# A change to a kernel

A Trainium2 kernel in raw Bass. Each change is traced through the code before it is run; then its result is given, and at the end why.

## The inputs

From the reference program:

~~~python
D_MODEL = 2048
BATCH = 1
SEQ = 256
DEPTH = 2
CHUNK = 64
Q_BLOCK = 128
N_MIXERS = 2
RMS_EPS = 1e-6
NEG_INF = -1e30
MLA_HEADS = 16
MLA_Q_RANK = 512
MLA_KV_RANK = 512
MLA_NOPE = 128
MLA_ROPE = 64
MLA_V = 128
MLA_QK = MLA_NOPE + MLA_ROPE
MLA_IN = MLA_Q_RANK + MLA_KV_RANK + MLA_ROPE
ROPE_THETA = 10000.0
FOX_HEADS = 16
FOX_HEAD_DIM = D_MODEL // FOX_HEADS
FOX_IN = 4 * D_MODEL + FOX_HEADS
PEER_HEADS = 8
PEER_N_KEYS = 128
PEER_N_EXPERTS = PEER_N_KEYS * PEER_N_KEYS
PEER_D_KEY = 256
PEER_D_HALF = PEER_D_KEY // 2
PEER_TOPK = 16
PEER_TOKEN_BLOCK = 128
kernel_name = 'hybrid_mla_fox_peer_streaming_encoder'
_drawn_inputs = setup_inputs
def setup_inputs(seed: int = 0) -> dict:
    key = jax.random.key(seed)
    ks = jax.random.split(key, 24)
    f32 = jnp.float32
    n_a = (DEPTH + N_MIXERS - 1) // N_MIXERS
    n_b = DEPTH // N_MIXERS
    def nrm(k, shape, scale):
        return jax.random.normal(k, shape, f32) * scale
    def gain(k, shape):
        return 1.0 + 0.02 * jax.random.normal(k, shape, f32)
    x = jax.random.normal(ks[0], (BATCH, SEQ, D_MODEL), f32)
    start = jax.random.randint(ks[1], (BATCH, 1), 0, 8 * SEQ, dtype=jnp.int32)
    positions = (start + jnp.arange(SEQ, dtype=jnp.int32)[None, :]).astype(jnp.int32)
    fox_b_f = jnp.linspace(1.0, 6.0, FOX_HEADS, dtype=f32)[None, :] + 0.1 * jax.random.normal(ks[15], (n_b, FOX_HEADS), f32)
    return {
        'x': x,
        'positions': positions,
        'norm_mix_g': gain(ks[2], (DEPTH, D_MODEL)),
        'norm_ffn_g': gain(ks[3], (DEPTH, D_MODEL)),
        'mla_w_in': nrm(ks[4], (n_a, D_MODEL, MLA_IN), D_MODEL ** -0.5),
        'mla_g_qa': gain(ks[5], (n_a, MLA_Q_RANK)),
        'mla_w_qb': nrm(ks[6], (n_a, MLA_Q_RANK, MLA_HEADS * MLA_QK), MLA_Q_RANK ** -0.5),
        'mla_g_kva': gain(ks[7], (n_a, MLA_KV_RANK)),
        'mla_w_kvb': nrm(ks[8], (n_a, MLA_KV_RANK, MLA_HEADS * (MLA_NOPE + MLA_V)), MLA_KV_RANK ** -0.5),
        'mla_g_q': gain(ks[9], (n_a, MLA_QK)),
        'mla_g_k': gain(ks[10], (n_a, MLA_QK)),
        'mla_w_o': nrm(ks[11], (n_a, MLA_HEADS * MLA_V, D_MODEL), (MLA_HEADS * MLA_V) ** -0.5),
        'fox_w_in': nrm(ks[12], (n_b, D_MODEL, FOX_IN), D_MODEL ** -0.5),
        'fox_b_f': fox_b_f,
        'fox_g_q': gain(ks[13], (n_b, FOX_HEAD_DIM)),
        'fox_g_k': gain(ks[14], (n_b, FOX_HEAD_DIM)),
        'fox_w_o': nrm(ks[16], (n_b, D_MODEL, D_MODEL), D_MODEL ** -0.5),
        'peer_w_q': nrm(ks[17], (DEPTH, D_MODEL, PEER_HEADS * PEER_D_KEY), D_MODEL ** -0.5),
        'peer_sub_keys': nrm(ks[18], (DEPTH, 2, PEER_N_KEYS, PEER_D_HALF), PEER_D_HALF ** -0.5),
        'peer_u': nrm(ks[19], (DEPTH, PEER_N_EXPERTS, D_MODEL), D_MODEL ** -0.5),
        'peer_v': nrm(ks[20], (DEPTH, PEER_N_EXPERTS, D_MODEL), PEER_HEADS ** -0.5),
    }
def setup_inputs(seed=0):
    import zlib
    import numpy as np
    out = dict(_drawn_inputs(seed))
    spreads = {}
    factors = {'mla_g_qa': 2.809, 'mla_g_q': 2.806, 'mla_g_k': 2.916, 'fox_g_q': 5.53, 'fox_g_k': 5.787}
    for name, (base, spread) in spreads.items():
        noise = np.random.default_rng([zlib.crc32(name.encode()), seed]).standard_normal(out[name].shape)
        drawn = base * np.exp(spread * noise) if base else spread * noise
        out[name] = jnp.asarray(drawn.astype(out[name].dtype))
    for name, factor in factors.items():
        out[name] = (out[name] * factor).astype(out[name].dtype)
    return out
~~~

## The kernel

This version passes the check below. Parts that the changes do not touch are left out, as marked.

~~~python
from contextlib import ExitStack
import numpy as np
import concourse.bass as bass
from concourse import mybir
ALU = mybir.AluOpType
ACT = mybir.ActivationFunctionType
AX_X = mybir.AxisListType.X
F32 = mybir.dt.float32
I32 = mybir.dt.int32
U32 = mybir.dt.uint32
F32R = mybir.dt.float32r
P = 128
NB = 2
T = NB * P
D = 2048
KC = D // P
TILE = 512
# ... lines 18 to 28 left out
PHEADS, KEYS, TOPK = 8, 128, 16
RING = 4
# ... lines 31 to 40 left out
PQ_TILES = 4
# ... lines 42 to 49 left out
WIDE = 2 * TILE
# ... lines 51 to 58 left out
OUT_BANKS = (3, 5)
# ... lines 60 to 65 left out
        self.sem, self.n = sem, n
# ... lines 67 to 76 left out
        self.eng, self.sem, self.base, self.n = eng, sem, 0, 0
# ... lines 78 to 88 left out
def rows_view(w):
    return w.rearrange("(k p) n -> p k n", p=P)
def hybrid_encoder(nc, x, positions, norm_mix_g, norm_ffn_g, mla_w_in, mla_g_qa, mla_w_qb, mla_g_kva,
                   mla_w_kvb, mla_g_q, mla_g_k, mla_w_o, fox_w_in, fox_b_f, fox_g_q, fox_g_k, fox_w_o,
                   peer_w_q, peer_sub_keys, peer_u, peer_v, inv_freq, out):
    with ExitStack() as ctx:
        def sb(name, shape, dt=F32):
            return ctx.enter_context(nc.sbuf_tensor(name, shape, dt))
# ... lines 97 to 101 left out
        def sem(name):
            return ctx.enter_context(nc.semaphore(name))
        resid = sb("resid", [P, NB, D])
        normed, normed_at = sb_and_place("normed", [P, NB, D])
        normedT, normedT_at = sb_and_place("normedT", [P, KC, T])
# ... lines 107 to 111 left out
        x_high = parts_over("x_high", normedT_at, [KC, T])
        other = parts_over("other", normed_at, [KC, T])
        attn_lows = parts_over("attn_lows", share_at, [KC, T])
        room, room_at = sb_and_place("room", [P, 2 * RING * D])
# ... lines 116 to 151 left out
        scores = share[:, 0:D]
# ... lines 153 to 155 left out
        mask_mla = sb("mask_mla", [P, T])
        decayT = mask_mla
        mask_fox = sb("mask_fox", [P, T])
        upto = sb("upto", [P, T])
        iota = sb("iota", [P, TOPK])
        inv_row = sb("inv_row", [P, HALF])
        pos_i = sb("pos_i", [P, NB], I32)
        pos_f = sb("pos_f", [P, NB])
        trig = sb("trig", [P, 2 * NB * ROPE])
        cos2 = trig[:, 0:NB * ROPE].rearrange("p (b r) -> p b r", b=NB)
        sin2 = trig[:, NB * ROPE:2 * NB * ROPE].rearrange("p (b r) -> p b r", b=NB)
        w_forget = trig[:, :].rearrange("p (k n) -> p k n", k=KC)
        g_qa, g_kva = share[:, 0:Q_RANK], share[:, Q_RANK:Q_RANK + KV_RANK]
# ... lines 169 to 174 stand in the diff
        k_rot = sb("k_rot", [P, NB, ROPE])
        fl = k_rot[:, :, :].rearrange("p b r -> p (b r)")[:, 0:6 * HEADS].rearrange("p (m h) -> p m h", m=6)
        keysT = sb("keysT", [P, 4, KEYS])
        stat = sb("stat", [P, 96])
        n_sum, n_root, n_inv = stat[:, 0:2], stat[:, 2:4], stat[:, 4:6]
# ... lines 180 to 184 left out
        pick = sb("pick", [P, 2, KEYS])
        work = sb("work", [P, 2 * TOPK, TOPK])
        work_flat = work[:, :, :].rearrange("p a b -> p (a b)")
        pick_flat = pick[:, :, :].rearrange("p c n -> p (c n)")
# ... lines 189 to 192 left out
        top_i = sb("top_i", [P, 2, TOPK], U32)
        top_if = sb("top_if", [P, 2, TOPK])
        cand = sb("cand", [P, TOPK * TOPK])
        best = sb("best", [P, TOPK])
        best_pos = sb("best_pos", [P, TOPK], U32)
        pair = sb("pair", [P, 2, TOPK], U32)
        pair_f = sb("pair_f", [P, 2 * TOPK])
        key_f = sb("key_f", [P, 2 * TOPK])
        soft = sb("soft", [P, 4])
        soft_e = sb("soft_e", [P, TOPK])
        gates = sb("gates", [P, 2, TOPK])
        index = sb("index", [P, 2, TOPK], U32)
        dots = sb("dots", [P, RING])
# ... lines 206 to 211 stand in the diff
        def keep(n):
            kept_at[0] += n
            return kept[:, kept_at[0] - n:kept_at[0]]
        past_kT = keep(HEADS * P).rearrange("p (h t) -> p h t", h=HEADS)
        past_v = keep(D)
# ... lines 217 to 222 left out
        assert kept_at[0] <= KC * TILE
        b_scores = (scores_ahead, scores)
# ... lines 225 to 228 left out
        psum = ctx.enter_context(nc.psum_tensor("psum", [P, 8, TILE], F32))
        def gbank(half, b):
            return psum[:, 2 * half + b, :]
# ... lines 232 to 244 left out
        dve_steps, act_steps = sem("dve_steps"), sem("act_steps")
        w_full = [sem(f"w_full{i}") for i in range(2)]
        w_used = [sem(f"w_used{i}") for i in range(2)]
        g_full = [sem(f"g_full{i}") for i in range(2)]
# ... lines 249 to 254 stand in the diff
        unit_high, unit_low, unit_used = sem("unit_high"), sem("unit_low"), sem("unit_used")
        forget_loaded = sem("forget_loaded")
        stage_full = [sem(f"stage_full{r}") for r in range(STAGES)]
        stage_used = sem("stage_used")
# ... lines 259 to 267 left out
        pq_full = [sem(f"pq_full{r}") for r in range(PQ_TILES)]
        axpy_done, queried = sem("axpy_done"), sem("queried")
        ht_full, ht_done, ht_low = sem("ht_full"), sem("ht_done"), sem("ht_low")
# ... lines 271 to 277 left out
        o_added = sem("o_added")
        query_full, query_done, match_full, match_done = (
            sem(n) for n in ("query_full", "query_done", "match_full", "match_done"))
# ... lines 281 to 283 left out
        pick_ready, pick_used = sem("pick_ready"), sem("pick_used")
        best_ready, exp_ready, gate_ready, index_ready = (
            sem(n) for n in ("best_ready", "exp_ready", "gate_ready", "index_ready"))
        u_full = [sem(f"u_full{r}") for r in range(RING)]
        v_full = [sem(f"v_full{r}") for r in range(RING)]
# ... lines 289 to 291 left out
        class Attn:
            def __init__(self, layer, nh, tiles, w0, g0):
# ... lines 294 to 299 left out
                def ev(name, n):
                    return Events(sem(f"{name}{layer}"), n)
# ... lines 302 to 324 left out
        S_IN = 0
        S_O0 = S_IN + 2
# ... lines 327 to 330 left out
        S_O, G_O = (S_O0,), (G_O0,)
# ... lines 332 to 346 left out
        def psum_tile(n):
            m = n + (G_IN if n < S_O0 else G_O0 - S_O0)
            return m % 2, m // 2
# ... lines 350 to 363 left out
        def _(sp):
            def load_tile(half, number, parts):
                sp.wait_ge(w_used[half], number + 1)
                assert len(parts) == 4
                for dst, src in parts:
                    sp.dma_start(dst, src).then_inc(w_full[half], 16)
# ... lines 370 to 373 left out
            def load_gains(p, g):
                sp.dma_start(gain_row, g.broadcast_to([P, D])).then_inc(gains_loaded, 16)
            for b in range(NB):
                sp.dma_start(resid[:, b, :], x[0, b * P:(b + 1) * P, :]).then_inc(x_loaded[b], 16)
            load_gains(0, norm_mix_g[0:1, :])
            def load_quarters(n, i, w, cols, width=TILE, free=False):
                for q in range(4):
                    if not free:
                        if q < 3:
                            sp.wait_ge(unit_used, 3 * (n + 2 * i - 1) + q + 1)
                        else:
                            half, number = psum_tile_before(n, i)
                            sp.wait_ge(g_full[half], 2 * number + 2)
                    sp.dma_start(values(q, width), w[:, 4 * q:4 * q + 4, cols]).then_inc(unit_full[q], 16)
            def all_used(n):
                half, number = psum_tile(n)
                sp.wait_ge(g_full[half], 2 * number + 2)
            def halves_used(n):
                for half in range(2):
                    sp.wait_ge(w_used[half], n // 2 + 1)
            def small_operands():
                count = 0
                for dst, src in (
# ... lines 397 to 403 left out
                    (g_qrope[:, :], mla_g_q[0:1, NOPE:MLA_QK].broadcast_to([P, ROPE])),
                    (g_krope[:, :], mla_g_k[0:1, NOPE:MLA_QK].broadcast_to([P, ROPE])),
                    (g_qa[:, :], mla_g_qa.broadcast_to([P, Q_RANK])),
                    (g_kva[:, :], mla_g_kva.broadcast_to([P, KV_RANK])),
                    (b_f[:, :], fox_b_f.broadcast_to([P, HEADS])),
                    (keys_n[:, :, :], peer_sub_keys.rearrange("l c n d -> n (l c) d")),
                ):
                    sp.dma_start(dst, src).then_inc(small_loaded, 16)
                    count += 1
                assert count == N_SMALL
            w_in = rows_view(mla_w_in[0])
            sp.dma_start(rope_w, w_in[:, :, Q_RANK + KV_RANK:Q_RANK + KV_RANK + ROPE]).then_inc(rope_loaded, 16)
            for t in range(2):
# ... lines 417 to 422 stand in the diff
                for t, (w, n) in enumerate(((w_qb, 2 * MLA_QK), (w_kvb, 2 * (NOPE + VDIM)))):
                    half, number = mla.w(g, t)
                    load_tile(half, number, quarters(half, w, bass.ds(g * n, n), n))
            halves_used(W_PQ0)
            w = rows_view(mla_w_o[0])
            with sp.Fori(0, 2) as i:
                for t in range(2):
# ... lines 430 to 440 stand in the diff
                                 w[:, 4 * q:4 * q + 4, h * 2 * P:(h + 1) * 2 * P]).then_inc(pq_full[r], 16)
            fw = rows_view(fox_w_in[0])
            sp.wait_ge(o_added, 1)
            sp.dma_start(w_forget, fw[:, :, 4 * D:4 * D + HEADS]).then_inc(forget_loaded, 16)
            sp.wait_ge(queried, PHEADS - 2)
            def staged(job, m):
                n = LOADS * job + m
                if n >= STAGES:
                    sp.wait_ge(stage_used, n - STAGES + 1)
                return n % STAGES
            def stage_gain(job, m, g):
                r = staged(job, m)
                sp.dma_start(stage[:, r].rearrange("p c n -> p (c n)"),
                             g.broadcast_to([P, D])).then_inc(stage_full[r], 16)
            def stage_wide(job, m, w, e, c0):
                r = staged(job, m)
                sp.dma_start(wide(r), w[:, 2 * e:2 * e + 2, c0:c0 + WIDE]).then_inc(stage_full[r], 16)
            ow, qw = rows_view(fox_w_o[0]), rows_view(peer_w_q[1])
# ... lines 459 to 470 left out
            for b in range(NB):
                sp.wait_ge(peer_added, NB + b + 1)
                sp.dma_start(out[0, b * P:(b + 1) * P, :], resid[:, b, :]).then_inc(stored, 16)
            sp.wait_ge(stored, 16 * NB)
        @block.gpsimd
        def _(pool):
# ... lines 477 to 503 left out
            def low_parts_looped(n0, tiles):
                with pool.Fori(0, tiles) as i:
                    low_parts([n0 + i])
            u_table, v_table = (a.rearrange("l n d -> (l n) d") for a in (peer_u, peer_v))
            def gather_u(n):
                number, s, r = n // SLOTS, n % SLOTS, n % RING
                if s == 0:
                    pool.wait_ge(index_ready, number + 1)
                if n >= RING:
                    pool.wait_ge(dot_done, n - RING + 1)
                pool.indirect_dma_start(u_ring[:, r, :], None, u_table,
                                        bass.IndirectOffsetOnAxis(index[:, number % 2, s:s + 1], 0)
# ... lines 516 to 521 stand in the diff
                pool.indirect_dma_start(v_ring[:, r, :], None, v_table,
                                        bass.IndirectOffsetOnAxis(index[:, number % 2, s:s + 1], 0)
                                        ).then_inc(v_full[r], 16)
            pool.wait_ge(unit_high, 1)
# ... lines 526 to 530 left out
            low_parts_looped(S_O0, 4)
# ... lines 532 to 539 left out
        def _(pe):
            for s in (*w_used,):
                pe.sem_inc(s, 1)
            def transpose(dst, src, k=P):
                return pe.transpose(dst, src, ident[0:k, 0:k])
# ... lines 545 to 553 stand in the diff
                    last.then_inc(ht_full, 1)
            def norm_transposes(p):
                for b in range(NB):
                    block_transposes(p, b)
                pe.wait_ge(ht_low, 8 * (p // 2 + 1))
            def split_gemm(n, i, width, high, low, chunks_ready=None, steps=()):
                gh, gn = psum_tile_at(n, i)
                for q in range(4):
                    pe.wait_ge(unit_low, 4 * (n + 2 * i) + q + 1)
                    if chunks_ready is not None:
                        pe.wait_ge(attn_low, chunks_ready + q + 1)
                    for b in range(NB):
                        if q == 0:
                            pe.wait_ge(evac[gh], 2 * gn + b + 1)
                        for c in range(4):
                            k = 4 * q + c
                            rows = slice(b * P, (b + 1) * P)
                            dst = gbank(gh, b)[:, 0:width]
                            pe.matmul(dst, high[:, k, rows], w_high[:, k, 0:width], start=k == 0, stop=False)
                            pe.matmul(dst, high[:, k, rows], w_low[:, k, 0:width], start=False, stop=False)
                            last = pe.matmul(dst, low[:, k, rows], w_high[:, k, 0:width],
                                             start=False, stop=k == KC - 1)
                        if q == 3:
                            last.then_inc(g_full[gh], 1)
                        elif b == NB - 1:
                            last.then_inc(unit_used, 1)
                        if steps:
                            steps.pop(0)()
# ... lines 582 to 602 left out
            def latent():
# ... lines 604 to 611 left out
                split_gemm(S_IN + 1, 0, KV_RANK, x_high, other,
                           steps=[lambda: None] * 5 + [lambda: turned(0, 0), lambda: turned(0, 1)])
# ... lines 614 to 629 left out
            def attention(at, g):
# ... lines 631 to 657 left out
                def values(j):
# ... lines 659 to 661 left out
                    if j == 0:
                        for t in range(at.tiles - 2, at.tiles):
                            gh, gn = at.g(g, t)
                            pe.wait_ge(evac[gh], 2 * gn + 4)
# ... lines 666 to 683 left out
            def mla_products(g, t):
                (wh, wn), (gh, gn) = mla.w(g, t), mla.g(g, t)
                n = (2 * MLA_QK, 2 * (NOPE + VDIM))[t]
                def piece(b, ks):
                    if ks[0] == 0:
                        pe.wait_ge(w_full[wh], 64 * (wn + 1))
                        pe.wait_ge(evac[gh], 2 * gn + b + 1)
# ... lines 691 to 693 left out
                    if ks[-1] == RC - 1:
                        last.then_inc(g_full[gh], 1)
                return [lambda b=b, ks=ks: piece(b, ks)
                        for b in range(NB) for ks in (range(0, RC // 2), range(RC // 2, RC))]
            def release(g, t):
                (wh, wn), (gh, gn) = mla.w(g, t), mla.g(g, t)
                pe.wait_ge(g_full[gh], 2 * gn + 2)
                pe.sem_inc(w_used[wh], 1)
            def mla_groups():
# ... lines 703 to 711 left out
                with pe.Fori(0, mla.groups - 1) as g:
# ... lines 713 to 716 left out
                    steps, kv = attention(mla, g), mla_products(g + 1, 1)
                    for i, step in enumerate(steps):
# ... lines 719 to 721 left out
                        run(kv[i:i + 1])
                for kind in range(2):
                    qk_transposes(mla, mla.groups - 1, kind, [])
                release(mla.groups - 1, 1)
# ... lines 726 to 739 stand in the diff
                                     normedT[:, k, :], start=k == 0, stop=k == KC - 1)
                if s % 4 == 3:
                    last.then_inc(query_full, 1)
            def match(h):
                pe.wait_ge(query_full, 2 * h + 2)
                pe.sem_inc(queried, 1)
                pe.wait_ge(query_done, 2 * h + 2)
                pe.wait_ge(match_done, h)
                for b in range(NB):
                    for c in range(2):
                        last = pe.matmul(psum[:, 6 + b, c * KEYS:(c + 1) * KEYS], peer_qT[:, c, b * P:(b + 1) * P],
                                         keysT[:, c, :], start=True, stop=True)
# ... lines 752 to 761 stand in the diff
                    pe.wait_ge(first_copied, 2 * (b + 1))
                    for c in range(2):
# ... lines 764 to 773 stand in the diff
                pe.sem_inc(queried, 1)
                pe.sem_inc(query_full, 2)
                first_matches(1)
            def accumulate(n):
                r, at = n % RING, n % WINDOW
                if at == 0 and n:
                    pe.wait_ge(peer_added, n // WINDOW)
                if n == 0:
                    pe.wait_ge(ht_done, 16)
                pe.wait_ge(diag_ready, n + 1)
                pe.wait_ge(v_full[r], 16 * (n // RING + 1))
                for q in range(PE_BANKS):
                    mm = pe.matmul(psum[:, q, :], diag[:, r, :], v_ring[:, r, q * TILE:(q + 1) * TILE],
                                   start=at == 0, stop=at == WINDOW - 1, skip_group_check=True)
                mm.then_inc(mm_done, 1)
            def b_transposes(b, ffn, quads):
                pe.wait_ge(bn_done, 2 * b + ffn + 1)
                if not ffn and quads[0] == 0:
                    if b == 0:
                        pe.wait_ge(match_done, PHEADS)
# ... lines 794 to 969 left out
        def _(act):
            chain = Chain(act, act_steps)
            for s in evac:
                act.sem_inc(s, 2)
            def square_root(dst, src, width, ready):
                return nc.scalar.activation(dst, src, ACT.Sqrt, bias=EPS, scale=1.0 / width).then_inc(ready, 1)
            def norm(p):
                for b in range(NB):
# ... lines 978 to 984 stand in the diff
                                                    accum_out=n_sum[:, b:b + 1]))
                    chain.settle()
                    square_root(n_root[:, b:b + 1], n_sum[:, b:b + 1], D, norm_root)
                if p % 2:
                    return
                for b in range(NB):
                    if p == 0:
                        high_parts(S_IN, qs=(b,))
                    copy_transposed(p, b)
                    if p == 0 and b == 0:
                        act.wait_ge(rope_loaded, 16)
                        nc.scalar.activation(rope_high[:, :, :], rope_w, ACT.Copy).then_inc(rope_split, 1)
# ... lines 997 to 1004 stand in the diff
                for q in qs:
                    act.wait_ge(unit_full[q], 16 * (n + 1))
                    nc.scalar.activation(quarter(w_high, q, width), values(q, width), ACT.Copy).then_inc(unit_high, 1)
            def out_projection(at):
                at.ot_done.done(act, at.groups - 1, at.ot_done.n - 1)
                for c in range(4):
                    nc.scalar.activation(other[:, 4 * c:4 * c + 4, :], attnT[:, 4 * c:4 * c + 4, :],
                                         ACT.Copy).then_inc(attn_high, 1)
                for t in range(1, 4):
                    high_parts(S_O[at.layer] + t)
            def copy_out(gt, b, dst, n, func=ACT.Copy):
                gh, gn = gt
                act.wait_ge(g_full[gh], 2 * gn + b + 1)
                nc.scalar.activation(dst, gbank(gh, b)[:, 0:n], func).then_inc(evac[gh], 1)
            def latent():
# ... lines 1020 to 1025 left out
                def turned(t):
                    for b in range(NB):
                        act.wait_ge(lat_full, 2 * t + b + 1)
                        nc.scalar.activation((cqT, ckvT)[t][:, :, b * P:(b + 1) * P],
                                             sbank(b)[:, 0:RC * P].rearrange("p (c t) -> p c t", c=RC),
                                             ACT.Copy).then_inc(lat_done, 1)
# ... lines 1032 to 1059 left out
            def attention_steps(at, g, between=None):
# ... lines 1061 to 1069 left out
                def probs_copy(j):
# ... lines 1071 to 1073 left out
                    nc.scalar.activation(probsT[:, j % 2, 0:b + 1, :], pt_bank(j % 2)[:, 0:b + 1, :],
                                         ACT.Copy).then_inc(at.pt_done.sem, 1)
                def out_copy(j):
# ... lines 1077 to 1079 left out
                    nc.scalar.activation(attnT[:, bass.ds(at.nh * g + h, 1), b * P:(b + 1) * P], ot_bank(j % 2).unsqueeze(1),
                                         ACT.Copy).then_inc(at.ot_done.sem, 1)
# ... lines 1082 to 1120 left out
            def slot(n):
# ... lines 1122 to 1124 left out
                if n >= RING:
                    act.wait_ge(axpy_done, n - RING + 1)
# ... lines 1127 to 1130 left out
                chain.step(nc.scalar.activation(acts[:, 1, r:r + 1], acts[:, 0, r:r + 1], ACT.Copy,
                                                scale=gates[:, number % 2, s:s + 1]))
                if n >= RING:
                    act.wait_ge(mm_done, n - RING + 1)
                chain.settle()
                nc.scalar.activation(diag[:, r, :], ident[:, :], ACT.Copy,
                                     scale=acts[:, 1, r:r + 1]).then_inc(diag_ready, 1)
# ... lines 1138 to 1140 left out
                                     accum_out=soft[:, 1:2]).then_inc(exp_ready, 1)
            def copy_first_queries(b):
                for c in range(2):
                    act.wait_ge(first_query, 2 * b + c + 1)
# ... lines 1145 to 1160 stand in the diff
                act.wait_ge(match_full, h)
                nc.scalar.activation(peer_qT[:, c, :], psum[:, 4 + c, 0:T], ACT.Copy).then_inc(query_done, 1)
# ... lines 1163 to 1171 stand in the diff
                else:
                    act.wait_ge(peer_added, b + 1)
                chain.step(nc.scalar.activation(normed[:, b, :], resid[:, b, :], ACT.Square,
                                                accum_out=n_sum[:, b:b + 1]))
                chain.settle()
                square_root(n_root[:, b:b + 1], n_sum[:, b:b + 1], D, bn_root)
            def b_copies(b, ffn, quads):
                for q in quads:
                    act.wait_ge(bt_full, 8 * b + 4 * ffn + q + 1)
                    nc.scalar.activation(b_xT[:, 4 * q:4 * q + 4, :],
                                         psum[:, 3 + q, :].rearrange("p (k t) -> p k t", k=4),
                                         ACT.Copy).then_inc(bt_done, 1)
# ... lines 1184 to 1188 left out
            def in_copy(b, i):
# ... lines 1190 to 1192 left out
                if t < 2:
                    act.wait_ge(qk_full, 2 * (4 * b + 2 * g + t))
                    if b == 1:
                        act.wait_ge(index_ready, 2 * PHEADS)
                    nc.scalar.activation(b_raw[b], src, ACT.Copy).then_inc(in_evac, 1)
                elif t == 2:
# ... lines 1199 to 1202 left out
                    nc.scalar.activation(dst, src, ACT.Copy).then_inc(in_evac, 1)
# ... lines 1204 to 1209 left out
            def qk_copy(b, g, kind, half):
# ... lines 1211 to 1217 left out
                nc.scalar.activation(dst, psum[:, 6, :].rearrange("p (h t) -> p h t", h=4), ACT.Copy,
                                     scale=g_cols[:, 2 + kind:3 + kind]).then_inc(qk_copied, 1)
# ... lines 1220 to 1225 left out
            def probs_copy(b, h):
# ... lines 1227 to 1231 left out
                nc.scalar.activation(b_probsT[:, 0:b + 1, :],
                                     psum[:, 7, 0:(1 + b) * P].rearrange("p (k t) -> p k t", k=b + 1),
                                     ACT.Copy).then_inc(pt_done, 1)
            def out_copy(b, h):
                act.wait_ge(ot_full, HEADS * b + h + 1)
                nc.scalar.activation(b_attnT[:, h, :], psum[:, 7, T:T + P], ACT.Copy).then_inc(ot_done, 1)
            def pq_copy(b, half):
                act.wait_ge(stage_used, pq_summed(b, half))
                act.wait_ge(pqt_full, 4 * b + 2 * half)
                nc.scalar.activation(b_v, psum[:, 3:5, :].rearrange("p k n -> p (k n)"), ACT.Copy).then_inc(pq_evac, 1)
            def pq_turned(b, i):
# ... lines 1243 to 1245 left out
                nc.scalar.activation(b_qT[:, 0:4, :], psum[:, 5, :].rearrange("p (h t) -> p h t", h=4),
                                     ACT.Copy).then_inc(pqt_done, 1)
            def pq_scores(b, i):
                act.wait_ge(score_full, 4 * b + i + 1)
                nc.scalar.activation(b_scores[b][:, i * TILE:(i + 1) * TILE], psum[:, 6, :], ACT.Copy).then_inc(score_done, 1)
# ... lines 1251 to 1308 left out
            nc.scalar.activation(raw_v[0:ROPE, 0, T:2 * T], psum[0:ROPE, 6, 0:T], ACT.Copy).then_inc(rope_out, 1)
            act.wait_ge(keys_full, 1)
            nc.scalar.activation(keysT[:, :, :], psum[:, 7, :].rearrange("p (m n) -> p m n", m=4),
                                 ACT.Copy).then_inc(keys_done, 1)
            act.wait_ge(rope_turned, 1)
            nc.scalar.activation(raw_v[:, :, 0:ROPE], psum[:, 6, T:T + 2 * ROPE].rearrange("p (b r) -> p b r", b=NB),
                                 ACT.Copy).then_inc(rope_done, 1)
# ... lines 1316 to 1325 left out
        def _(dve):
# ... lines 1327 to 1332 left out
            def angles():
# ... lines 1334 to 1350 left out
                step(V.scalar_tensor_tensor(out=ang[:, 1], in0=ang[:, 0], scalar=-1.0, in1=ang[:, 0],
                                            op0=ALU.mult, op1=ALU.max))
                chain.settle()
                V.tensor_scalar(ang[:, 1], ang[:, 1], -1.0, TWO_PI / 4, ALU.mult, ALU.add).then_inc(angles_ready, 1)
                step(V.tensor_scalar(g_cols[:, 0:1], g_cols[:, 0:1], MLA_QK ** -0.5, None, ALU.mult))
                step(V.tensor_scalar(g_cols[:, 2:3], g_cols[:, 2:3], HD ** -0.5, None, ALU.mult))
                step(V.tensor_scalar(g_qrope[:, :], g_qrope[:, :], MLA_QK ** -0.5, None, ALU.mult))
                dve.wait_ge(trig_ready, 1)
                step(V.tensor_scalar(sin2[:, :, 0:HALF], ang[:, 2], -1.0, None, ALU.mult))
                step(V.tensor_copy(sin2[:, :, HALF:ROPE], ang[:, 2]))
                step(V.tensor_copy(cos2[:, :, 0:HALF], ang[:, 3]))
# ... lines 1362 to 1368 stand in the diff
                    dve.wait_ge(gains_loaded, 16 * (p + 1))
                    V.scalar_tensor_tensor(out=normed[:, b, :], in0=resid[:, b, :], scalar=n_inv[:, b:b + 1],
                                           in1=gain_row, op0=ALU.mult, op1=ALU.mult).then_inc(norm_done, 1)
                if p % 2 == 0:
                    dve.wait_ge(ht_full, 8 * (p + 1))
                    for b in range(NB):
                        for q in range(4):
                            dve.wait_ge(ht_done, 8 * p + 4 * b + q + 1)
                            chunks, rows = slice(4 * q, 4 * q + 4), slice(b * P, (b + 1) * P)
                            V.tensor_tensor(other[:, chunks, rows],
                                            psum[:, 4 * b + q, :].rearrange("p (k t) -> p k t", k=4),
                                            x_high[:, chunks, rows], ALU.subtract).then_inc(ht_low, 1)
# ... lines 1381 to 1390 left out
            def latent():
# ... lines 1392 to 1401 left out
                for t, (raw, g) in enumerate(((raw_q, g_qa), (raw_k, g_kva))):
                    for b in range(NB):
                        dve.wait_ge(evac[(G_IN + t) % 2], 2 * ((G_IN + t) // 2) + b + 3)
# ... lines 1405 to 1409 left out
                    for b in range(NB):
                        V.scalar_tensor_tensor(out=(qn, kn)[t][:, b, :], in0=raw[:, b, :],
                                               scalar=l_inv[:, 2 * t + b:2 * t + b + 1], in1=g[:, :],
                                               op0=ALU.mult, op1=ALU.mult).then_inc(lat_norm, 1)
            def head_norms(at, g, kind, part=None):
# ... lines 1415 to 1418 left out
                gh, gn = at.g(g, kind)
                for b in range(NB if part != 1 else 0):
                    dve.wait_ge(evac[gh], 2 * gn + b + 3)
# ... lines 1422 to 1444 left out
                for b in range(NB):
                    def per_head(n):
                        return inv[:, b * nh:(b + 1) * nh].unsqueeze(2).broadcast_to([P, nh, n])
                    if at.fox:
                        V.tensor_tensor(dst[:, b, :].rearrange("p (h d) -> p h d", h=nh),
                                        raw[:, b, :].rearrange("p (h d) -> p h d", h=nh), per_head(P),
                                        ALU.mult).then_inc(at.qk_norm.sem, 1)
# ... lines 1452 to 1462 left out
                    else:
                        src = raw[:, b, :].rearrange("p (h d) -> p h d", h=nh)
                        step(V.tensor_tensor(nope, src[:, :, 0:NOPE], per_head(NOPE), ALU.mult))
                        V.tensor_tensor(rope, k_rot[:, b, :].unsqueeze(1).broadcast_to([P, nh, ROPE]),
                                        per_head(ROPE), ALU.mult).then_inc(at.qk_norm.sem, 1)
            def attention(at, g, between=None):
                nj = len(at.jobs)
                mask = mask_fox if at.fox else mask_mla
                def mask_and_max(j):
# ... lines 1472 to 1476 left out
                    V.tensor_tensor_reduce(masked[:, j % 2, 0:n], sbank(j % 2)[:, 0:n], mask[:, T - n:T], 1.0,
                                           LOWEST, ALU.add, ALU.max, row_max[:, j:j + 1]).then_inc(at.masked.sem, 1)
                    at.masked.done(dve, g, j)
                    V.tensor_scalar(neg_max[:, j:j + 1], row_max[:, j:j + 1], -1.0, None,
                                    ALU.mult).then_inc(at.negated.sem, 1)
                def finish(j):
# ... lines 1483 to 1488 left out
                    if at.fox:
                        if j == 0:
                            gh, gn = at.g(g, 3)
                            dve.wait_ge(evac[gh], 2 * gn + 4)
# ... lines 1493 to 1523 left out
            def add_projection(at):
                for c in range(4):
                    dve.wait_ge(attn_high, 4 * at.layer + c + 1)
# ... lines 1527 to 1543 stand in the diff
                if number < PHEADS:
                    src = pick
                else:
                    src = (scores, scores_ahead, scores)[number // PHEADS - 1][:, h * 2 * KEYS:(h + 1) * 2 * KEYS]
                    src = src.rearrange("p (c n) -> p c n", c=2)
                if part == 0:
                    if number < PHEADS:
                        dve.wait_ge(pick_ready, number + 1)
                    elif number < 2 * PHEADS:
                        dve.wait_ge(match_done, h + 1)
# ... lines 1554 to 1567 left out
                if part == 1:
# ... lines 1569 to 1583 left out
                    V.tensor_scalar(soft[:, 0:1], best[:, 0:1], -1.0, None, ALU.mult).then_inc(best_ready, 1)
                if part == 2:
# ... lines 1586 to 1603 left out
                    V.tensor_tensor(index[:, p, :], key_f[:, 0:TOPK], key_f[:, TOPK:2 * TOPK],
                                    ALU.add).then_inc(index_ready, 1)
# ... lines 1606 to 1608 left out
                    V.tensor_scalar(gates[:, p, :], soft_e[:, :], soft[:, 2:3], None, ALU.mult).then_inc(gate_ready, 1)
            def dot(n):
                r, b = n % RING, n // WINDOW % NB
                dve.wait_ge(u_full[r], 16 * (n // RING + 1))
                if n >= RING:
                    dve.wait_ge(diag_ready, n - RING + 1)
                V.tensor_tensor_reduce(u_ring[:, r, :], u_ring[:, r, :], normed[:, b, :], 1.0, 0.0,
                                       ALU.mult, ALU.add, dots[:, r:r + 1]).then_inc(dot_done, 1)
            def axpy(n):
                r, b = n % RING, n // WINDOW % NB
                dve.wait_ge(v_full[r], 16 * (n // RING + 1))
# ... lines 1620 to 1622 left out
                V.scalar_tensor_tensor(out=resid[:, b, PE_COLS:D], in0=v_ring[:, r, PE_COLS:D],
                                       scalar=acts[:, 1, r:r + 1], in1=resid[:, b, PE_COLS:D],
                                       op0=ALU.mult, op1=ALU.add).then_inc(axpy_done, 1)
            def close(window):
# ... lines 1627 to 1629 left out
                V.tensor_tensor(resid[:, b, 0:PE_COLS], psum[:, 0:PE_BANKS, :].rearrange("p q n -> p (q n)"),
                                resid[:, b, 0:PE_COLS], ALU.add).then_inc(peer_added, 1)
            def b_norm(b, ffn):
# ... lines 1633 to 1638 left out
                V.scalar_tensor_tensor(out=normed[:, b, :], in0=resid[:, b, :], scalar=n_inv[:, b:b + 1],
                                       in1=stage[:, r].rearrange("p c n -> p (c n)"),
                                       op0=ALU.mult, op1=ALU.mult).then_inc(bn_done, 1)
                dve.wait_ge(bn_done, 2 * b + ffn + 1)
                dve.sem_inc(stage_used, 1)
            def forget_sums(b):
# ... lines 1645 to 1648 left out
                V.scalar_tensor_tensor(out=fl[:, 1, :], in0=fl[:, 0, :], scalar=-1.0, in1=fl[:, 0, :],
                                       op0=ALU.mult, op1=ALU.max).then_inc(forget_in, 1)
# ... lines 1651 to 1654 left out
            def decays(b):
                dve.wait_ge(decay_full, b + 1)
                V.tensor_scalar(decayT[0:HEADS, b * P:(b + 1) * P], psum[0:HEADS, 7, 0:P], -1.0, None,
                                ALU.mult).then_inc(decay_ready, 1)
            def qk_squares(b, g, kind):
                dve.wait_ge(in_evac, 8 * b + 4 * g + kind + 1)
                for h in range(GHEADS):
                    cols = slice(h * P, (h + 1) * P)
# ... lines 1663 to 1667 left out
            def qk_norm(b, g, kind):
# ... lines 1669 to 1672 left out
                V.tensor_tensor(src, src, h_inv[:, 0:GHEADS].unsqueeze(2).broadcast_to([P, GHEADS, P]),
                                ALU.mult).then_inc(qk_normed, 1)
            def mask_and_max(b, h):
# ... lines 1676 to 1678 left out
                V.tensor_tensor_reduce(b_masked[:, 0:n], psum[:, 6, 0:n], mask_fox[:, T - n:T], 1.0,
                                       LOWEST, ALU.add, ALU.max, row_max[:, c:c + 1]).then_inc(s_masked, 1)
                dve.wait_ge(s_masked, number + 1)
                V.tensor_scalar(neg_max[:, c:c + 1], row_max[:, c:c + 1], -1.0, None, ALU.mult).then_inc(s_neg, 1)
            def gated(b, h):
# ... lines 1684 to 1689 left out
                V.scalar_tensor_tensor(out=b_og, in0=psum[:, 5, 0:P], scalar=inv_sum[:, c:c + 1],
                                       in1=b_gate[b][:, j * P:(j + 1) * P],
                                       op0=ALU.mult, op1=ALU.mult).then_inc(og_done, 1)
            def out_add(b, half):
                dve.wait_ge(stage_used, out_summed(b, half))
                cols = resid[:, b, half * WIDE:(half + 1) * WIDE]
                bank = OUT_BANKS[half]
                V.tensor_tensor(cols, psum[:, bank:bank + 2, :].rearrange("p k n -> p (k n)"), cols,
                                ALU.add).then_inc(out_added, 1)
# ... lines 1699 to 1751 left out
def kernel(**inputs):
# ... lines 1753 to 1756 left out
    def add(name, a):
# ... lines 1758 to 1767 left out
~~~

## The check

Each version is built for the chip and then run in the instruction-level simulator with its race detector on. The run must end, and the outputs must be finite and agree with the reference within bounds. A version can fail by a data race, a semaphore race, a deadlock, NaN or inf, wrong values, a read of memory that it has not written, or a refusal by the build. The simulator fills memory that was never written with NaN and refuses most reads of bytes that still belong to an earlier tile.

## Change 1, to the kernel above

~~~diff
--- before.py
+++ after.py
@@ -169,6 +169,7 @@
         keys_n = share[:, 1024:1024 + 4 * P].rearrange("p (m d) -> p m d", m=4)
         ang = share[:, 1536:1536 + 4 * T // 4].rearrange("p (m b f) -> p m b f", m=4, b=NB)
         g_cols = sb("g_cols", [P, 4])
+        ffn_cols = sb("ffn_cols", [P, KC])
         g_qrope = sb("g_qrope", [P, ROPE])
         g_krope = sb("g_krope", [P, ROPE])
         b_f = sb("b_f", [P, HEADS])
@@ -206,6 +207,7 @@
         acts = sb("acts", [P, 2, RING])
         diag = sb("diag", [P, RING, P])
         pq_tile = wbuf[:, :, :, :].rearrange("p h k n -> p (h k n)").rearrange("p (r k n) -> p r k n", r=PQ_TILES, k=KC)
+        pq_first = room[:, 3 * RING * D // 2:2 * RING * D].rearrange("p (k n) -> p k n", k=KC)
         stage = wbuf[:, 0].rearrange("p k n -> p (k n)").rearrange("p (s c n) -> p s c n", s=STAGES, c=4)
         kept = wbuf[:, 1].rearrange("p k n -> p (k n)")
         kept_at = [0]
@@ -249,6 +251,8 @@
         evac = [sem(f"evac{i}") for i in range(2)]
         norm_root, norm_done = sem("norm_root"), sem("norm_done")
         unit_full = [sem(f"unit_full{q}") for q in range(4)]
+        ffn_loaded, raw_turned, raw_done, first_loaded = (
+            sem(n) for n in ("ffn_loaded", "raw_turned", "raw_done", "first_loaded"))
         rope_loaded, rope_split, rope_split2, rope_full, rope_out, rope_turned, rope_done = (
             sem(n) for n in ("rope_loaded", "rope_split", "rope_split2", "rope_full", "rope_out", "rope_turned",
                              "rope_done"))
@@ -417,6 +421,8 @@
                 load_quarters(S_IN + t, 0, w_in, slice(t * Q_RANK, (t + 1) * Q_RANK), free=t == 0)
                 if t == 0:
                     small_operands()
+                    sp.dma_start(ffn_cols[:, :], norm_ffn_g[0:1, :].rearrange("o (k p) -> p (o k)", p=P)
+                                 ).then_inc(ffn_loaded, 16)
             all_used(S_IN + 1)
             w_qb, w_kvb = rows_view(mla_w_qb[0]), rows_view(mla_w_kvb[0])
             with sp.Fori(0, mla.groups) as g:
@@ -430,11 +436,12 @@
                     load_quarters(S_O0 + t, i, w, bass.ds(i * 2 * TILE + t * TILE, TILE))
             mla.ot_done.done(sp, mla.groups - 1, mla.ot_done.n - 1)
             load_gains(1, norm_ffn_g[0:1, :])
+            sp.dma_start(pq_first, rows_view(peer_w_q[0])[:, :, 0:2 * P]).then_inc(first_loaded, 16)
             all_used(S_O0 + 3)
             w = rows_view(peer_w_q[0])
-            for h in range(PHEADS):
-                r = h % PQ_TILES
-                if h >= PQ_TILES:
+            for h in range(1, PHEADS):
+                r = (h - 1) % PQ_TILES
+                if h > PQ_TILES:
                     sp.wait_ge(queried, h - PQ_TILES + 1)
                 for q in range(4):
                     sp.dma_start(pq_tile[:, r, 4 * q:4 * q + 4, :],
@@ -516,6 +523,8 @@
                                         ).then_inc(u_full[r], 16)
             def gather_v(n):
                 number, s, r = n // SLOTS, n % SLOTS, n % RING
+                if n == RING // 2:
+                    pool.wait_ge(queried, 1)
                 if n >= RING:
                     pool.wait_ge(mm_done, n - RING + 1)
                     pool.wait_ge(axpy_done, n - RING + 1)
@@ -545,9 +554,7 @@
             def block_transposes(p, b):
                 pe.wait_ge(norm_done, 2 * p + b + 1)
                 for q in range(4):
-                    if b and p % 2:
-                        pe.wait_ge(ht_done, 8 * p + q + 1)
-                    bank = q if p % 2 else 4 * b + q
+                    bank = 4 * b + q
                     for c in range(4):
                         k = 4 * q + c
                         last = transpose(psum[:, bank, c * P:(c + 1) * P], normed[:, b, k * P:(k + 1) * P])
@@ -726,14 +733,22 @@
                 run(attention(mla, mla.groups - 1))
             def out_projection(at):
                 s0 = S_O[at.layer]
-                for t in range(2):
-                    split_gemm(s0 + t, 0, TILE, other, attn_lows, None if t else 4 * at.layer)
-                for t in range(2):
-                    split_gemm(s0 + 2 + t, 0, TILE, other, attn_lows)
+                for t in range(4):
+                    steps = [lambda: None] * 3 + [lambda b=b: raw_transposes(t - 1, b) for b in range(NB)] if t else []
+                    split_gemm(s0 + t, 0, TILE, other, attn_lows, None if t else 4 * at.layer, steps)
+            def raw_transposes(t, b):
+                half, number = psum_tile(S_O0 + t)
+                pe.wait_ge(evac[half], 2 * number + b + 3)
+                if t >= 2:
+                    pe.wait_ge(raw_done, 2 * t + b - 3)
+                for c in range(4):
+                    k = 4 * t + c
+                    last = transpose(psum[:, 4 + (2 * t + b) % 4, c * P:(c + 1) * P], resid[:, b, k * P:(k + 1) * P])
+                last.then_inc(raw_turned, 1)
             def queries(h, s):
-                c, r = s // 4, h % PQ_TILES
+                c, r = s // 4, (h - 1) % PQ_TILES
                 if s % 4 == 0:
-                    pe.wait_ge(pq_full[r], 64 * (h // PQ_TILES + 1))
+                    pe.wait_ge(pq_full[r], 64 * ((h - 1) // PQ_TILES + 1))
                     pe.wait_ge(query_done, 2 * (h - 1) + c + 1)
                 for k in range(s % 4 * 4, s % 4 * 4 + 4):
                     last = pe.matmul(psum[:, 4 + c, 0:T], pq_tile[:, r, k, c * P:(c + 1) * P],
@@ -752,10 +767,10 @@
                 last.then_inc(match_full, 1)
             def first_head():
                 def first_queries(b):
-                    pe.wait_ge(ht_done, 8 + 4 * (b + 1))
+                    pe.wait_ge(raw_done, 2 * 3 + b + 1)
                     for c in range(2):
                         for k in range(KC):
-                            last = pe.matmul(psum[:, 4 + c, b * P:(b + 1) * P], pq_tile[:, 0, k, c * P:(c + 1) * P],
+                            last = pe.matmul(psum[:, 4 + c, b * P:(b + 1) * P], pq_first[:, k, c * P:(c + 1) * P],
                                              normedT[:, k, b * P:(b + 1) * P], start=k == 0, stop=k == KC - 1)
                         last.then_inc(first_query, 1)
                 def first_matches(b):
@@ -764,10 +779,10 @@
                         last = pe.matmul(psum[:, 6 + b, c * KEYS:(c + 1) * KEYS], peer_qT[:, c, b * P:(b + 1) * P],
                                          keysT[:, c, :], start=True, stop=True)
                     last.then_inc(match_full if b else first_match, 1)
-                block_transposes(1, 0)
-                pe.wait_ge(pq_full[0], 64)
+                raw_transposes(3, 0)
+                pe.wait_ge(first_loaded, 16)
                 first_queries(0)
-                block_transposes(1, 1)
+                raw_transposes(3, 1)
                 first_matches(0)
                 first_queries(1)
                 pe.wait_ge(first_query, 4)
@@ -978,7 +993,9 @@
                     if p == 0:
                         act.wait_ge(x_loaded[b], 16)
                     elif p % 2:
-                        act.wait_ge(o_added, p // 2 + 1)
+                        for t in range(2, 4):
+                            half, number = psum_tile(S_O0 + t)
+                            act.wait_ge(evac[half], 2 * number + b + 3)
                     else:
                         act.wait_ge(peer_added, NB)
                     chain.step(nc.scalar.activation(squares[:, b, :], resid[:, b, :], ACT.Square,
@@ -997,8 +1014,8 @@
             def copy_transposed(p, b):
                 for q in range(4):
                     act.wait_ge(ht_full, 8 * p + 4 * b + q + 1)
-                    bank = q if p % 2 else 4 * b + q
-                    dst = (normedT if p % 2 else x_high)[:, 4 * q:4 * q + 4, b * P:(b + 1) * P]
+                    bank = 4 * b + q
+                    dst = x_high[:, 4 * q:4 * q + 4, b * P:(b + 1) * P]
                     nc.scalar.activation(dst, psum[:, bank, :].rearrange("p (k t) -> p k t", k=4),
                                          ACT.Copy).then_inc(ht_done, 1)
             def high_parts(n, width=TILE, qs=range(4)):
@@ -1145,16 +1162,17 @@
                     nc.scalar.activation(peer_qT[:, c, b * P:(b + 1) * P], psum[:, 4 + c, b * P:(b + 1) * P],
                                          ACT.Copy).then_inc(first_copied, 1)
             def first_head():
-                copy_transposed(1, 0)
                 copy_first_queries(0)
-                copy_transposed(1, 1)
                 act.wait_ge(first_match, 1)
-                nc.scalar.activation(pick_flat, psum[:, 6, 0:2 * KEYS], ACT.Copy).then_inc(pick_ready, 1)
+                act.wait_ge(norm_done, 2 + NB)
+                nc.scalar.activation(pick_flat, psum[:, 6, 0:2 * KEYS], ACT.Copy,
+                                     scale=n_inv[:, 0:1]).then_inc(pick_ready, 1)
                 copy_first_queries(1)
                 act.wait_ge(first_copied, 4)
                 act.sem_inc(query_done, 2)
                 act.wait_ge(match_full, 1)
-                nc.scalar.activation(scores[:, 0:2 * KEYS], psum[:, 7, 0:2 * KEYS], ACT.Copy).then_inc(match_done, 1)
+                nc.scalar.activation(scores[:, 0:2 * KEYS], psum[:, 7, 0:2 * KEYS], ACT.Copy,
+                                     scale=n_inv[:, 1:2]).then_inc(match_done, 1)
                 soften(0)
             def copy_queries(h, c):
                 act.wait_ge(query_full, 2 * h + c + 1)
@@ -1163,9 +1181,10 @@
             def copy_matches(h):
                 act.wait_ge(match_full, h + 1)
                 act.wait_ge(pick_used, h)
-                nc.scalar.activation(pick_flat, psum[:, 6, 0:2 * KEYS], ACT.Copy).then_inc(pick_ready, 1)
+                nc.scalar.activation(pick_flat, psum[:, 6, 0:2 * KEYS], ACT.Copy,
+                                     scale=n_inv[:, 0:1]).then_inc(pick_ready, 1)
                 nc.scalar.activation(scores[:, h * 2 * KEYS:(h + 1) * 2 * KEYS], psum[:, 7, 0:2 * KEYS],
-                                     ACT.Copy).then_inc(match_done, 1)
+                                     ACT.Copy, scale=n_inv[:, 1:2]).then_inc(match_done, 1)
             def b_square(b, ffn):
                 if ffn:
                     act.wait_ge(out_added, 2 * (b + 1))
@@ -1362,7 +1381,11 @@
                 step(V.tensor_copy(cos2[:, :, HALF:ROPE], ang[:, 3]))
                 chain.settle()
             def norm(p):
+                if p:
+                    keep_turned(3, 0)
                 for b in range(NB):
+                    if p and b:
+                        keep_turned(3, 1)
                     dve.wait_ge(norm_root, 2 * p + b + 1)
                     step(V.reciprocal(n_inv[:, b:b + 1], n_root[:, b:b + 1]))
                     chain.settle()
@@ -1527,17 +1550,25 @@
                     chunks = slice(4 * c, 4 * c + 4)
                     V.tensor_tensor(attn_lows[:, chunks, :], attnT[:, chunks, :],
                                     other[:, chunks, :], ALU.subtract).then_inc(attn_low, 1)
-                g0 = G_O[at.layer]
-                with dve.Fori(0, 2) as i:
-                    for t in range(2):
-                        gh, gn = (g0 + t) % 2, (g0 + t) // 2 + i
-                        for b in range(NB):
-                            dve.wait_ge(g_full[gh], 2 * gn + b + 1)
-                            cols = resid[:, b, bass.ds(i * 2 * TILE + t * TILE, TILE)]
-                            V.tensor_tensor(cols, gbank(gh, b), cols, ALU.add).then_inc(evac[gh], 1)
-                for t in range(2):
-                    dve.wait_ge(evac[(g0 + t) % 2], 2 * ((g0 + t) // 2 + 1) + 4)
+                dve.wait_ge(ffn_loaded, 16)
+                for t in range(4):
+                    half, number = psum_tile(S_O0 + t)
+                    for b in range(NB):
+                        dve.wait_ge(g_full[half], 2 * number + b + 1)
+                        cols = resid[:, b, t * TILE:(t + 1) * TILE]
+                        V.tensor_tensor(cols, gbank(half, b), cols, ALU.add).then_inc(evac[half], 1)
+                    for b in range(NB if t < 3 else 0):
+                        keep_turned(t, b)
+                for t in range(2, 4):
+                    half, number = psum_tile(S_O0 + t)
+                    dve.wait_ge(evac[half], 2 * number + 4)
                 dve.sem_inc(o_added, 1)
+            def keep_turned(t, b):
+                chunks = slice(4 * t, 4 * t + 4)
+                dve.wait_ge(raw_turned, 2 * t + b + 1)
+                V.tensor_tensor(normedT[:, chunks, b * P:(b + 1) * P],
+                                psum[:, 4 + (2 * t + b) % 4, :].rearrange("p (k t) -> p k t", k=4),
+                                ffn_cols[:, chunks].unsqueeze(2).broadcast_to([P, 4, P]), ALU.mult).then_inc(raw_done, 1)
             def choose(number, part):
                 layer, b, p = number // (NB * PHEADS), number // PHEADS % NB, number % 2
                 h = number % PHEADS
~~~

### Trace

1. Hunks, in order.
- 169: adds `ffn_cols` [P, 16] in SBUF, 64 bytes per partition.
- 206: `pq_first` = room columns 12288..16383, viewed [P, 16, 256].
- 249: four semaphores: ffn_loaded, raw_turned, raw_done, first_loaded.
- 417: DMA of `norm_ffn_g[0]` into `ffn_cols`.
- 430: head 0's query weights go to `pq_first`; heads 1..7 go to `pq_tile` slot (h-1)%4.
- 516: `gather_v(2)` waits for `queried` 1.
- 545: `block_transposes` loses its odd-p path.
- 726: `out_projection` interleaves `raw_transposes` of resid; `queries` uses the shifted slot.
- 752, 764: `first_head` uses raw_done, `pq_first` and `raw_transposes(3, b)`.
- 978: ACT's norm(1) waits on evac in place of o_added.
- 997: `copy_transposed` loses its odd-p path.
- 1145, 1163: `first_head` on ACT drops both `copy_transposed(1, b)` calls; score copies take `scale=n_inv`.
- 1362: DVE's norm(1) calls `keep_turned(3, b)`.
- 1527: the projection loop is unrolled, and `keep_turned` writes `normedT` times the gain.

2. Arithmetic. Does deferring the norm keep the scores? Query and match are linear. The match output has tokens on partitions, so `scale=n_inv[:, 0:1]` for block 0 and `n_inv[:, 1:2]` for block 1 multiply each token's row. The gain lies along D, which is `normedT`'s partition and chunk, and "o (k p) -> p (o k)" gives `ffn_cols[p, k] = g[128k+p]`. The values agree with the former path up to rounding. The wait `norm_done, 2 + NB` = 4 orders both n_inv columns before the first scaled copy.

3. `steps` in `out_projection`. The expression parses as `(A + B) if t else []`. The lambdas read `t` while that iteration's `split_gemm` pops them, so t-1 is current. Eight (q, b) visits pop five entries: visits 4 and 5 run `raw_transposes(t-1, 0)` and `(t-1, 1)`. These write banks 4..7, while the open accumulation groups are in banks 0..3.

4. Bank reuse in `raw_transposes`. Bank is 4 + (2t+b)%4. (0,0) uses 4, (0,1) 5, (1,0) 6, (1,1) 7, then (2,0) uses 4 again and waits raw_done 1, which is (0,0) read. (2,1) waits 2, (3,0) waits 3, (3,1) waits 4. Each names the reader of its own bank. In `first_head`, `first_queries(0)` waits raw_done 7, so banks 4 and 5 (counts 5 and 6) are read; `first_matches(0)` writes bank 6, read by count 7; bank 7 is written by `first_matches(1)` after count 8. No bank conflict here.

5. Does the projection loop deadlock? `raw_transposes(0, b)` waits evac at 2*number+b+3, which counts the initial 2, the earlier tiles and this tile's blocks through b. DVE increments that after `g_full`, then waits raw_turned 2t+b+1, which PE supplies inside tile t+1. From DVE, tile t+1's start needs only tile t-1's evacuation, done before DVE's wait. Tile 3's transposes are in `first_head` and its `keep_turned` in norm(1). This ring of waits advances.

6. `normedT` shares bytes with `x_high`, whose users belong to the input projection. Its writes come after a long chain of completed PE work. `normed` shares bytes with `other`; DVE writes it after all `g_full` waits of tile 3, b=1, so the matmuls that read `other` have ended. ACT's `squares` write for b=0 may now start while tile 3, b=1 still multiplies, since only evac for b=0 is awaited. Whether `squares` overlays an operand lies in left-out lines; it stays undecided.

7. `pq_first` lies in v_ring's last two slots if the room is split u then v. `gather_v(2)` waits queried 1, and PE increments it after `pe.wait_ge(first_query, 4)`, so all reads of `pq_first` are complete. What room's last quarter holds during the projection is in left-out lines.

8. `pq_tile` slots now: heads 1, 2, 3, 4 in slots 0..3, heads 5, 6, 7 in slots 0, 1, 2. For h=5 the load waits queried 2, meaning head 1 consumed; h=7 waits 4, head 3 consumed. `pq_full` waits 64*((h-1)//4+1), matching the fills. Next comes the unchanged `sp.wait_ge(queried, PHEADS - 2)`, that is 6: heads 0..5 consumed. Stage loads then fill `wbuf[:, 0]`, which is pq slots 0 and 1. Formerly those held heads 4 and 5. Slot 1 now holds head 6, which queried 6 does not cover, and `staged` has no wait for n < STAGES. A stage load can overwrite head 6's weights while PE reads them. That is a race, if execution gets to queried 6.

9. Removed blocks and their increments. `copy_transposed(1, 0)` and `(1, 1)` each issued four copies with `.then_inc(ht_done, 1)`. With p=0, norm(0) gives 2 × 4 = 8 increments. The former p=1 calls raised ht_done from 8 to 16, consistent with the old waits `8 + 4 * (b + 1)` = 12 and 16. Who still waits for these? `accumulate` is not touched by any hunk and has `if n == 0: pe.wait_ge(ht_done, 16)`.

10. Could another increment fill the gap? ACT's `norm` returns early for `p % 2`. Layer 1 has its own `b_copies`, which increments bt_done. No printed line other than `copy_transposed` raises ht_done, and the earlier exact counts 9..16 leave no room for a stray increment before that point. `copy_transposed(1, ...)` could not serve as a source either, since PE no longer makes `block_transposes(1, b)`, so ht_full also stays at 8. ht_done ends at 8 and PE stops at `accumulate(0)`.

11. What hangs. With PE stopped, mm_done stays 0. `gather_v(4)` waits mm_done 1, and ACT's slot(4) waits mm_done 1. `close` cannot finish, so peer_added never reaches the counts that the output stores await: SP holds at `sp.wait_ge(peer_added, NB + b + 1)` at the latest. There is no timing under which it frees itself.

12. Is the race of step 8 met before the hang? The queried count 6 needs `match(5)`, and the match for h waits match_done h on earlier heads; copies wait `pick_used`, so DVE must pass through several `choose` calls. `index` is double buffered: writing number 2 replaces number 0's rows, whose gathers need ring slots released by mm_done. That release never happens, so queried is expected to stop below 6. The exact interleaving of PE's queries with accumulate is left out, so this order is likely, not proved.

13. Smaller checks. The transposing load of `ffn_cols` is strided but is 2048 short elements, far under 65,535 descriptors per engine, and DVE waits ffn_loaded 16 before use. `keep_turned` has one PSUM input and one SBUF input, which the Trainium skill's PSUM rule allows for VectorE. The broadcast of `ffn_cols` is a step of zero on a read.

14. Weighing: the certain fault is ht_done, which can only reach 8 while `accumulate(0)` requires 16. The stage overwrite of head 6's slot is a second fault, probably behind the hang. The possible overlays of `squares` and of room cannot be settled from the printed lines. The forecast is a deadlock.

Verdict before the run: it deadlocks (chance of passing: 3 in 100).

### Result

The version was refused by the build.

~~~text
ValueError: Your last dimension for in_norm_ffn_g_dram ap.ap=[[1, 128], [128, 16]] isn't contiguous! This results in O(n) DMAs for 1 element each. Fix or silence with `dma_start(..., allow_slow_non_contiguous=True)` or `with nc.allow_non_contiguous_dma(reason=...)`, which add [1, 1] padding
  line 1796, in kernel: hybrid_encoder(nc, *args, out)
  line 367, in hybrid_encoder: @block.sync
  line 424, in _: sp.dma_start(ffn_cols[:, :], norm_ffn_g[0:1, :].rearrange("o (k p) -> p (o k)", p=P)
~~~

## Trying a fix

The refused load is `sp.dma_start(ffn_cols[:, :], ...)`, added by the hunk at 417. With "o (k p) -> p (o k)" the partition dimension is [1, 128] and the last one is [128, 16]: 16 elements, each 128 elements from the next. Every one of the 2048 gains becomes a transfer of its own. This repair reads contiguous rows and still delivers g[128k+p] at `ffn_cols[p, k]`. Sixteen rows of 128 go into `diag`, which no printed line uses before `slot`; PE turns them into bank 7 and DVE copies them out. Bank 7 is next written by `raw_transposes(1, 1)`, after that copy. Two faults that the refusal hid are mended too: step 9's wait for ht_done 16, whose bank protection the evac waits in `raw_transposes` now give, and step 8's stage loads, which need queried 7.

~~~diff
--- before.py
+++ after.py
@@ -252,6 +252,6 @@
         norm_root, norm_done = sem("norm_root"), sem("norm_done")
         unit_full = [sem(f"unit_full{q}") for q in range(4)]
-        ffn_loaded, raw_turned, raw_done, first_loaded = (
-            sem(n) for n in ("ffn_loaded", "raw_turned", "raw_done", "first_loaded"))
+        ffn_loaded, ffn_turned, raw_turned, raw_done, first_loaded = (
+            sem(n) for n in ("ffn_loaded", "ffn_turned", "raw_turned", "raw_done", "first_loaded"))
         rope_loaded, rope_split, rope_split2, rope_full, rope_out, rope_turned, rope_done = (
             sem(n) for n in ("rope_loaded", "rope_split", "rope_split2", "rope_full", "rope_out", "rope_turned",
@@ -422,5 +422,5 @@
                 if t == 0:
                     small_operands()
-                    sp.dma_start(ffn_cols[:, :], norm_ffn_g[0:1, :].rearrange("o (k p) -> p (o k)", p=P)
+                    sp.dma_start(diag[0:KC, 0, :], norm_ffn_g[0:1, :].rearrange("o (k p) -> (o k) p", p=P)
                                  ).then_inc(ffn_loaded, 16)
             all_used(S_IN + 1)
@@ -450,5 +450,5 @@
             sp.wait_ge(o_added, 1)
             sp.dma_start(w_forget, fw[:, :, 4 * D:4 * D + HEADS]).then_inc(forget_loaded, 16)
-            sp.wait_ge(queried, PHEADS - 2)
+            sp.wait_ge(queried, PHEADS - 1)
             def staged(job, m):
                 n = LOADS * job + m
@@ -735,6 +735,10 @@
                 s0 = S_O[at.layer]
                 for t in range(4):
-                    steps = [lambda: None] * 3 + [lambda b=b: raw_transposes(t - 1, b) for b in range(NB)] if t else []
+                    steps = [lambda: None] * 3
+                    steps += [lambda b=b: raw_transposes(t - 1, b) for b in range(NB)] if t else [gain_transpose]
                     split_gemm(s0 + t, 0, TILE, other, attn_lows, None if t else 4 * at.layer, steps)
+            def gain_transpose():
+                pe.wait_ge(ffn_loaded, 16)
+                transpose(psum[:, 7, 0:KC], diag[0:KC, 0, :], KC).then_inc(ffn_turned, 1)
             def raw_transposes(t, b):
                 half, number = psum_tile(S_O0 + t)
@@ -794,6 +798,4 @@
                 if at == 0 and n:
                     pe.wait_ge(peer_added, n // WINDOW)
-                if n == 0:
-                    pe.wait_ge(ht_done, 16)
                 pe.wait_ge(diag_ready, n + 1)
                 pe.wait_ge(v_full[r], 16 * (n // RING + 1))
@@ -1551,5 +1553,7 @@
                     V.tensor_tensor(attn_lows[:, chunks, :], attnT[:, chunks, :],
                                     other[:, chunks, :], ALU.subtract).then_inc(attn_low, 1)
-                dve.wait_ge(ffn_loaded, 16)
+                dve.wait_ge(ffn_turned, 1)
+                step(V.tensor_copy(ffn_cols[:, :], psum[:, 7, 0:KC]))
+                chain.settle()
                 for t in range(4):
                     half, number = psum_tile(S_O0 + t)
~~~

Both sides of the load now end in 128 contiguous elements, so the refusal should go. The gain transpose runs after the first `attn_low` wait, when bank 7 is likely free, and DVE settles its copy before `keep_turned` reads it. The waits of steps 8 and 9 are put right without a new ring. Open risks are a left-out alias of `diag`, `squares` or the last quarter of `room`, and a left-out wait that relied on the old order. Those weigh heavily. Chance of passing: 57 in 100.

The patched version passed the check.

The run confirms that the refusal is gone and that no check objects to the patched version; it was not run on a chip. It tested no hunk alone, so the edits for steps 8 and 9 are not proven singly. That `diag` and bank 7 are free rested partly on left-out lines. The patch cures the fault. It gives up the direct load, and some overlap: a wait inside `staged`, only for stages over slot 1, would keep more.

## Why change 1 failed

The deciding rule comes from the message: in raw Bass, a DMA's last dimension may not step by more than one element unless the slow form is allowed. The Trainium skill's DMA page gives the reason: a strided last dimension lowers to one descriptor per element. Before the change no line loaded `ffn_cols`, and the neighbouring load of `keys_n` rearranges but keeps `d` last, which is contiguous. The message objects to the one-element transfers, not to the values that the load would deliver.

On a chip. The build refuses this version, so no program exists and nothing reaches a chip.

The trace in hindsight. Step 13 missed the cause, though what it states is true. It saw that the load "is strided but is 2048 short elements, far under 65,535 descriptors per engine" and closed on the descriptor limit. That limit concerns a DMA that never completes. That the builder accepts a stepped last dimension was assumed, and a refusal by the build comes before any hang. So the forecast of a deadlock in step 14 and in the verdict was wrong for this version.

The hang of steps 9 to 11 was ranked first but was never reached: not run. On the printed lines it holds. The overwrite of head 6's slot in step 8 also holds by the printed counts, unless a wait in the left-out lines of the stage loads covers it, and it too was not run. Step 12 only guessed at their order. The patched version has neither of these two faults.

To carry over. When a change adds a DMA whose DRAM side is rearranged or sliced with a step, write out the step and count of each dimension on the DRAM side. In raw Bass, if the last one with a count above 1 steps by more than one element, this builder refuses the call unless the call itself or an enclosing `nc.allow_non_contiguous_dma` gives permission.
